# A change to a kernel

A Trainium2 kernel in raw Bass. Each change is traced through the code before it is run; then its result is given, and at the end why.

## The inputs

From the reference program:

~~~python
D_MODEL = 1024
BATCH = 1
SEQ = 512
DEPTH = 1
D_MIX = D_MODEL
ATTN_WIDTH = D_MIX // 2
SSM_WIDTH = D_MIX - ATTN_WIDTH
QK_NOPE_DIM = 128
QK_ROPE_DIM = 64
V_HEAD_DIM = 128
N_ATTN_HEADS = ATTN_WIDTH // V_HEAD_DIM
Q_RANK = D_MODEL // 4
KV_RANK = D_MODEL // 8
ROPE_THETA = 10000.0
Q_BLOCK = 128
SSM_GROUP_CH = 16
SSM_GROUPS = SSM_WIDTH // SSM_GROUP_CH
SSM_STATE = 64
DT_MIN = 1e-3
DT_MAX = 1e-1
EPS = 1e-6
SPLITS = (Q_RANK, KV_RANK, QK_ROPE_DIM, ATTN_WIDTH, SSM_WIDTH, SSM_WIDTH)
D_IN = sum(SPLITS)
DEPTH_2 = 2
HEAD_DIM = 64
N_NSA_HEADS = 8
N_NSA_KV = 2
NSA_GROUP = N_NSA_HEADS // N_NSA_KV
N_FOX_HEADS = 8
MIX_WIDTH = (N_NSA_HEADS + N_FOX_HEADS) * HEAD_DIM
N_BRANCH = 3
CMP_LEN = 32
CMP_STRIDE = 16
CMP_HIDDEN = 256
SEL_BLOCK = 64
SEL_TOPK = 16
WINDOW = 512
SEL_Q_BLOCK = 32
ROPE_THETA_2 = 500000.0
ROPE_DIMS = HEAD_DIM // 4
D_FF = 4 * D_MODEL
NORM_EPS = 1e-6
NEG_INF = -1e30
FORCED_SCORE = 1e4
NSA_Q_COLS = N_NSA_HEADS * HEAD_DIM
def setup_inputs(seed=0):
    out = dict(first_inputs(seed))
    for name, value in second_inputs(seed + 1).items():
        if name != "x":
            out[name + "_2"] = value
    return out
def setup_inputs(seed=0):
    import zlib
    import numpy as np
    out = dict(_drawn_inputs(seed))
    spreads = {}
    factors = {'s5_lam_re': 200.0,
     'b_glu': 8.0,
     'b_nsa_gate_2': 36.326,
     'cmp_pos_k_2': 8.0,
     'cmp_b1_k_2': 64.0,
     'cmp_b2_k_2': 200.0,
     'cmp_b1_v_2': 8.0,
     'cmp_b2_v_2': 6.528,
     's5_lam_im': 24.896,
     's5_log_dt': 26.168,
     's5_b_re': 34.376,
     's5_b_im': 34.432,
     's5_c_re': 34.008,
     's5_c_im': 34.472}
    for name, (base, spread) in spreads.items():
        noise = np.random.default_rng([zlib.crc32(name.encode()), seed]).standard_normal(out[name].shape)
        drawn = base * np.exp(spread * noise) if base else spread * noise
        out[name] = __import__('jax').numpy.asarray(drawn.astype(out[name].dtype))
    for name, factor in factors.items():
        out[name] = (out[name] * factor).astype(out[name].dtype)
    return out
~~~

## The kernel

This version passes the check below. Parts that the changes do not touch are left out, as marked.

~~~python
from contextlib import ExitStack
from collections import namedtuple
import numpy as np
import concourse.bass as bass
from concourse import mybir
F32 = mybir.dt.float32
F32R = mybir.dt.float32r
I32 = mybir.dt.int32
ALU = mybir.AluOpType
ACT = mybir.ActivationFunctionType
AX_X = mybir.AxisListType.X
P = 128
SEQ = 512
D = 1024
# ... lines 15 to 26 left out
HD = 64
# ... lines 28 to 40 left out
NPJ, NPM = 24, 6
FG, NG = 8, NF // 8
J_OUT, J_MLP = NPJ, NPJ + KD
# ... lines 44 to 146 left out
def build(nc, a, out, first=True, second=True):
    names = (
        "x_in0 x_in1 x_in2 x_in3 rows_in consts_in small_in postgain_in wring0 wring1 wring2 wring3 wring4 wring5 wring6 wring7 "
        "cols_ps cols_ready const_set "
        "sq rstd xn xT x_gained x_hi hT w_hi w_lo x_new out_ps post_sq post_y post_rstd "
        "proj proj_sb perm rot rot_cos gate_e gate "
# ... lines 153 to 160 left out
    with ExitStack() as ctx:
        sem = namedtuple("Semaphores", names)(*[ctx.enter_context(nc.semaphore("s_" + n)) for n in names])
# ... lines 163 to 166 left out
        psum = ctx.enter_context(nc.psum_tensor("ps", [P, 8, 512], F32))
        ps = [psum[:, b, :] for b in range(8)]
# ... lines 169 to 173 left out
        ident, swap2 = sb("ident", P), sb("swap2", P)
        tri, cos2, sin2 = sb("tri", SEQ), sb("cos2", SEQ), sb("sin2", SEQ)
# ... lines 176 to 178 left out
        postg = sb("postg", D)
# ... lines 180 to 192 left out
        mn, rs, rg = sb("mn", 4), sb("rs", NU), sb("rg", 3, 8)
        cmn, csum = sb("cmn", NH), sb("csum", NH)
        BIGW = 28672
        at_BIG = nc.sbuf_base
        BIG = sb("BIG", BIGW)
        def parts(name, byte, *free):
            return nc.alloc_sbuf_tensor_at(name, [P, *free], F32R, offset=byte)
        HT_R, WR_R = parts("HT_R", at_HT, KD, SEQ), parts("WR_R", at_WR, NS, 1024)
        def carve(at, *shape):
            n = int(np.prod(shape))
            assert at + n <= BIGW, (at, n)
            v = BIG[:, at:at + n]
            if len(shape) == 2:
                v = v.rearrange("p (a b) -> p a b", b=shape[1])
            if len(shape) == 3:
                v = v.rearrange("p (a b c) -> p a b c", b=shape[1], c=shape[2])
            return v
        qT, qrT = carve(0, 4, SEQ), carve(2048, 4, SEQ)
        ksT, kwT = carve(4096, 2, SEQ), carve(5120, 2, SEQ)
        fq, fk = carve(6144, NH, SEQ), carve(10240, NH, SEQ)
        vn, fv = carve(14336, T, 256), carve(15360, T, 512)
        U_HI = [parts(f"U_HI{i}", at_BIG + 4 * n, 1792) for i, n in enumerate((0, 1792, 24576))]
        U_LO = [parts(f"U_LO{i}", at_BIG + 4 * n, 1792) for i, n in enumerate((4096, 5888, 26368))]
        U_ALL = [BIG[:, n:n + 1792] for n in (4096, 5888, 26368)]
        A21_ = carve(3584, 2, 256)
        uT_hi, uT_lo = parts("uT_hi", at_BIG, FG, SEQ), parts("uT_lo", at_BIG + 4 * 4096, FG, SEQ)
        Y = carve(8192, T, D)
        A0 = 21504
        xn = carve(A0, 2, D)
        junk = carve(A0 + 2048, D)
        relu = [carve(7680, SEQ), nc.alloc_sbuf_tensor_at("relu1", [P, SEQ], F32, offset=at_ff + 4 * 1024)[:]]
        UP_HI = [parts("UP_HI0", at_ff, 1024), parts("UP_HI1", at_postg, 1024)]
        H11, H2 = ([parts(f"{n}{i}", at_BIG + 4 * (at + w * i), w) for i in range(2)] for n, at, w in (("H11", 28160, 256), ("H2", 14336, 512)))
        T_ALL = [carve(12288, 1024), carve(15360, 1024)]
        quarter = lambda t, half: Y[:, 2 * t:2 * t + 2, 512 * half:512 * half + 512]
        Z = [carve(A0, 2, 512), quarter(0, 0), quarter(1, 0), quarter(0, 1), quarter(1, 1), carve(A0 + 1024, 2, 512), carve(A0 + 2048, 2, 512)]
        HL_IN = [carve(17408, KD, SEQ), parts("HL_IN", at_BIG + 4 * 17408, KD, SEQ)]
        HL_MLP = [carve(17408, KD, SEQ), parts("HL_MLP", at_BIG + 4 * 17408, KD, SEQ)]
        WH_FIRST = parts("WH_FIRST", at_BIG + 4 * 6144, 8, 1024)
        WH_LAST = parts("WH_LAST", at_BIG + 4 * (A0 + 3072), 4, 1024)
        WH_MLP = [parts(f"WH_MLP{i}", at_BIG + 4 * n, 1024) for i, n in enumerate((12288, 13312, 15360, 16384))]
        WH_N1 = parts("WH_N1", at_BIG + 4 * (A0 + 4608), 4, 2, 288)
        WH_OUT = parts("WH_OUT", at_BIG, 6, 1024)
        WH_OUT6, WH_OUT7 = parts("WH_OUT6", at_BIG + 4 * 14336, 1024), parts("WH_OUT7", at_BIG + 4 * 6144, 1024)
        HL_MIX = [carve(17408, KD, SEQ), parts("HL_MIX", at_BIG + 4 * 17408, KD, SEQ)]
# ... lines 238 to 243 stand in the diff
        E = [carve(A0 + 5120, LP, 2 * NCMP), carve(A0 + 5120 + LP * 2 * NCMP, LP, 2 * NCMP)]
        PR = [carve(A0 + 3072, 2, SEQ), carve(A0 + 4096, 2, SEQ), carve(A0, 2, SEQ)]
        PT = carve(A0 + 5120, 4, SEQ)
        CS, CP = carve(A0, NH, 32), carve(A0 + 256, KVG, P)
        CX = carve(A0 + 512, KVG, P)
        CO = carve(A0 + 1024, NH // 2, SEQ)
        R_PRE1, R_QN, R_KVN, R_AO, R_SO = 0, 8, 10, 11, 15
        R_NORM, R_B1, R_POS, R_B2K, R_BF = 19, 51, 59, 123, 125
        def t_blocks(w, n):
            return w.rearrange("(k p) c -> p k c", p=P)[:, :, n[0]:n[1]]
        def down_count(l, half, i):
            return 8 * l + 4 * half + i + 1
        def step_done(l, n):
            return 7 * (NSTEP * l + n + 1)
        units = []
        def unit(name, slots, pieces, sema, value):
            units.append(Unit(name, slots, pieces, (sema, value)))
        def colblock(name, w, c, n, sema, value):
            unit(name, 1, [((0, n), t_blocks(w, (c, c + n)))], sema, value)
        def quad(name, pieces, sema, value):
            unit(name, 4, pieces, sema, value)
        if first:
            one_units(a, unit, colblock, quad, t_blocks, sem)
        B1 = int(first)
        if second:
            for l in range(DEPTH):
                w = a["w_in_2"][l]
                at = 0
                pieces = []
                for c, n in ((C_VS, P), (C_VW, P), (C_GATE, NGATE), (C_FF, 8)):
                    pieces.append(((at, n), t_blocks(w, (c, c + n))))
                    at += n
                pj = lambda n: NPJ * l + n + 1
                quad(f"n1_{l}", pieces, sem.proj, pj(3))
                for i, c in enumerate((C_KC, C_VC, C_KS, C_KW)):
                    colblock(f"t{4 + i}_{l}", w, c, P, sem.proj, pj(4 + i))
                for i, kind in enumerate("kv"):
                    w1 = a[f"cmp_w1_{kind}_2"][l]
                    unit(f"w1{kind}_{l}", 4, [(None, w1.rearrange("(k p) c -> p k c", p=P))], sem.hid_ps, 2 * l + i + 1)
                for i in range(4):
                    colblock(f"t{8 + i}_{l}", w, C_Q + P * i, P, sem.proj, pj(8 + i))
                quad(f"n2_{l}", [((0, 512), t_blocks(w, (C_FV, C_FV + 512)))], sem.proj, pj(15))
                for i in range(8):
                    colblock(f"t{16 + i}_{l}", w, C_FQ + P * i, P, sem.proj, pj(16 + i))
                for half in range(2):
                    quad(f"wo{half}_{l}", [((0, 512), t_blocks(a["w_out_2"][l], (512 * half, 512 * half + 512)))], sem.out_ps,
                         8 * (B1 + l) + 6 + 2 * half)
                def up_unit(f):
                    colblock(f"up{f}_{l}", a["w_up_2"][l], P * f, P, sem.up_ps, NF * l + f + 1)
                def step_units(d, sweep):
                    for i in range(2):
# ... lines 295 to 299 left out
                        unit(f"st{n}_{l}", 1, pieces, sem.prod, step_done(l, n))
# ... lines 301 to 310 left out
                for half in range(2):
                    for i in range(4):
                        f = F_PLAIN + 2 * i
                        wd = a["w_down_2"][l][P * f:P * f + 2 * P, 512 * half:512 * half + 512]
                        unit(f"dn{4 * half + i}_{l}", 1, [(None, wd.rearrange("(k p) c -> p k c", p=P))],
# ... lines 316 to 337 left out
        def split_of(j):
# ... lines 339 to 342 left out
            if j < NPJ:
                return f"t{j}", 0, None
            return f"wo{(j - J_OUT) // 4}", (j - J_OUT) % 4, None
        def parts_of(l, j):
            name, i, width = split_of(j)
            u = by_name[f"{name}_{l}"]
            if j < NPJ:
# ... lines 350 to 356 left out
        def split_hi(act, l, j):
            u, hi, lo, whole = parts_of(l, j)
            act.wait_ge(wring[u.slot], u.landed)
            if 8 <= j < 12:
                act.wait_ge(sem.proj, NPJ * l + 4)
            elif 12 <= j < 16:
                act.wait_ge(sem.proj, NPJ * l + j - 7)
            elif 20 <= j < NPJ:
                act.wait_ge(sem.proj, NPJ * l + j - 3)
# ... lines 366 to 370 left out
        def split(pe, l, j):
            pe.wait_ge(sem.w_lo, NSPLIT * l + j + 1)
            _, hi, lo, _ = parts_of(l, j)
            return hi, lo
        def up_parts(l, f):
            u = by_name[f"up{f}_{l}"]
            hi = WH_MLP[f] if f < 4 else UP_HI[f % 2]
            return u, hi[:], WR_R[:, u.slot, :], WR[:, u.slot, :]
        def up_hi(act, l, f):
            u, hi, lo, whole = up_parts(l, f)
            act.wait_ge(wring[u.slot], u.landed)
            if f == 5:
                act.wait_ge(sem.post_y, 8 * (B1 + 2 * l + 1))
# ... lines 384 to 390 left out
        def down_parts(l, i):
            u = by_name[f"dn{i}_{l}"]
# ... lines 393 to 405 left out
        def set_free(queue, l, n):
            if n < 2:
                queue.wait_ge(sem.up_ps, NF * l + 2 * n + 2)
            else:
                queue.wait_ge(sem.prod, step_done(l, n - 2))
        def step_hi(act, l, n):
            u, i = by_name[f"st{n}_{l}"], n % 2
# ... lines 413 to 418 left out
        def step_sums(dve, l, n):
            u, t = by_name[f"st{n}_{l}"], T_ALL[n % 2]
# ... lines 421 to 426 left out
        def step_lo(dve, l, n):
            u, i = by_name[f"st{n}_{l}"], n % 2
# ... lines 429 to 437 left out
        def step_right(l, n, b):
            u, i = by_name[f"st{n}_{l}"], n % 2
# ... lines 440 to 481 left out
        def norm_evacuate_one(engine, queue, t, half):
            i = 2 * t + half
            queue.wait_ge(sem.xT, i + 1)
# ... lines 485 to 506 left out
        def norm_hi(act, v, low, t):
            for i in (2 * t, 2 * t + 1):
                hi, _, whole = norm_parts(low, i)
# ... lines 510 to 543 left out
        def post_gained(dve, w, e):
# ... lines 545 to 548 left out
            nc.vector.tensor_tensor(Y[:, t, 512 * half:512 * half + 512], ps[post_bank(w, t, half)][:],
                                    postg[:, 512 * half:512 * half + 512], ALU.mult).then_inc(sem.post_y, 1)
        def post_add(dve, w, t):
            dve.wait_ge(sem.post_rstd, T * w + t + 1)
            dve.wait_ge(sem.post_y, 8 * w + order_of(w).index((t, 1)) + 1)
# ... lines 554 to 620 left out
        def dve_link(ins, eng=nc.vector):
            chains["dve"] += 1
            ins.then_inc(sem.dve_chain, 1)
            eng.wait_ge(sem.dve_chain, chains["dve"])
# ... lines 625 to 632 left out
        if first:
# ... lines 634 to 636 left out
            ZN = postg[:].rearrange("p (a n) -> p a n", a=2)
# ... lines 638 to 661 left out
            C8, S8 = (v[:].rearrange("p (g n) -> p g n", n=L) for v in (cos2, sin2))
# ... lines 663 to 1523 left out
        PAIRS = [(kind, j) for j in range(NH // 2) for kind in ("sel", "win")] + [("fox", j) for j in range(NH // 2)]
        def score_parts(l):
            return (3 * H1 + 1 if first else 0) + 6 * l
        def group_of(u):
            pair = u // 4
            return pair // 2 if pair < NH else pair - NH // 2
        def last_unit(group):
            return 8 * group + 7 if group < NH // 2 else 4 * (group + NH // 2) + 3
        def q_of(kind, h, t):
            tok = slice(P * t, P * t + P)
            if kind == "fox":
                return fq[0:HD + 2, h, tok]
            o = HD * (h % 2)
            return qrT[o:o + HD, h // 2, tok]
        def k_of(kind, h, n):
            if kind == "fox":
                return fk[0:HD + 2, h, 0:n]
            o = HD * (h % 2)
            return {"sel": ksT, "win": kwT}[kind][o:o + HD, h // 4, 0:n]
        def v_of(kind, h, b):
            if kind == "fox":
                return fv[:, b, HD * h:HD * h + HD]
            o = {"sel": 0, "win": P}[kind] + HD * (h // 4)
            return vn[:, b, o:o + HD]
        t_of = lambda u: T - 1 - u % 4
        def two_pe(pe, l):
            v = 1 + 2 * l
            w0 = B1 + 2 * l
            def bank_free(n):
                if n >= 8:
                    pe.wait_ge(sem.proj_sb, NPJ * l + n - 3)
            def wide_product(bank, j, low, tok=slice(0, SEQ)):
                w = split(pe, l, j)
                for k in range(KD):
                    last = product(bank[:, tok], [v[:, P * k:P * k + P] for v in w],
                                   [v[:, k, tok] for v in (HT_R, low[1])], k == 0, k == KD - 1)
                return last
            def natural(n, t, name, width):
                bank_free(n)
                for k in range(KD):
                    w = split(pe, l, (0 if name == "n1" else 12) + k // 2)
                    if name != "n1":
                        w = [v.rearrange("p (k c) -> p k c", c=512) for v in w]
                    x = [v[:, k, P * t:P * t + P] for v in (HT_R, HL_IN[1])]
                    last = product(proj_bank(n)[:, 0:width], x, [v[:, k % 2, :] for v in w], k == 0, k == KD - 1)
                last.then_inc(sem.proj, 1)
# ... lines 1570 to 1582 stand in the diff
                    pe.wait_ge(sem.cs_o, T * l)
                wv = block_of(f"w1{'kv'[i]}_{l}", pe, CMP_HID)
                for j in range(2):
                    for k in range(LP):
                        last = nc.tensor.matmul(ps[6 + i][:, 64 * j:64 * j + 2 * NCMP], wv[:, k, P * j:P * j + P],
                                                E[i][:, k, :], start=(k == 0), stop=(k == LP - 1))
                last.then_inc(sem.hid_ps, 1)
            def compressed():
                pe.wait_ge(sem.hid, 4 * l + 2)
                for j in range(2):
                    last = nc.tensor.matmul(ps[6][:, 0:2 * NCMP], w2k[:, l, j, :], hidk[:, j, 0:2 * NCMP],
                                            start=(j == 0), stop=(j == 1))
                last.then_inc(sem.kc_ps, 1)
                pe.wait_ge(sem.hid_rep, l + 1)
                for g in range(KVG):
                    for j in range(2):
                        last = nc.tensor.matmul(ps[7][:, HD * g:HD * g + HD], hidr[:, j, g, :, :].rearrange("p r n -> p (r n)"),
                                                w2v[:, l, j, :], start=(j == 0), stop=(j == 1))
                last.then_inc(sem.vc_ps, 1)
            def forget_transpose():
                pe.wait_ge(sem.proj_sb, NPJ * l + 4)
                if l:
                    pe.wait_ge(sem.vc, l)
                for t in range(T):
                    last = nc.tensor.transpose(ps[7][0:8, P * t:P * t + P], gf[:, t, NGATE:NGATE + 8], ident[:])
                last.then_inc(sem.ff_T, 1)
            def cmp_scores(t):
                if t == 0:
                    pe.wait_ge(sem.kc, l + 1)
                    pe.wait_ge(sem.rot, NPM * (l + 1))
                else:
                    pe.wait_ge(sem.cs_p, T * l + t)
                for j in range(4):
                    last = nc.tensor.matmul(ps[4][:, HD * j:HD * j + HD], qT[:, j, P * t:P * t + P],
                                            kcBD[:, j // 2, :, :].rearrange("p o n -> p (o n)"), start=True, stop=True)
                last.then_inc(sem.cs_ps, 1)
            def cmp_transpose(t):
                pe.wait_ge(sem.cs_p, T * l + t + 1)
                if t:
                    pe.wait_ge(sem.cs_pT, T * l + t)
                for g in range(KVG):
                    last = nc.tensor.transpose(ps[5][:, P * g:P * g + P], CP[:, g, :], ident[:])
                last.then_inc(sem.cs_pT_ps, 1)
            def cmp_values(t):
                pe.wait_ge(sem.cs_pT, T * l + t + 1)
                if t == 0:
                    pe.wait_ge(sem.vc, l + 1)
                    pe.wait_ge(sem.kc, l + 1)
                else:
                    pe.wait_ge(sem.cs_o, T * l + t)
                for j in range(NH // 2):
                    h = 2 * (j % 2)
                    last = nc.tensor.matmul(ps[6][:, P * j:P * j + P], vBD[:, j // 2, h:h + 2, :].rearrange("p h d -> p (h d)"),
                                            CX[:, j // 2, :], start=True, stop=True)
                last.then_inc(sem.cs_o_ps, 1)
            for n in range(4):
                pe.wait_ge(sem.hT, 8 * v + 2 * n + 2)
                natural(n, n, "n1", 288)
                if n < 2:
                    norm_transpose(pe, v, n + 2)
            transposed(4)
            transposed(5)
# ... lines 1645 to 1667 stand in the diff
                if t < T:
                    cmp_scores(t)
                if 1 <= t <= T:
                    cmp_transpose(t - 1)
                if 2 <= t <= T + 1:
                    cmp_values(t - 2)
            def scores(u):
                kind, j = PAIRS[u // 4]
                t = t_of(u)
                if u == 0:
                    pe.wait_ge(sem.rot, NPM * (l + 1))
                    pe.wait_ge(sem.proj_sb, NPJ * l + 22)
                elif u == 1:
                    pe.wait_ge(sem.proj_sb, NPJ * (l + 1))
                elif u == 4 * NH:
                    pe.wait_ge(sem.aug_ones, l + 1)
                    pe.wait_ge(sem.ff_rows, 32 * (l + 1))
                if u < 4 * NH:
                    if u % 8 == 0:
                        pe.wait_ge(sem.score_lo, score_parts(l) + 3 + u // 8)
                    m, n, tok = ("sel", "win").index(kind), max(P * (t + 1), 256), slice(P * t, P * t + P)
                    for o in range(2):
                        if u >= 2:
                            pe.wait_ge(sem.s_exp, NU * l + 2 * (u - 2) + o + 1)
                        nc.tensor.matmul(s_bank(u, o)[:, 0:n], Q_HL[2 * j + o][:, tok], K_HI[m][:, j // 2, 0:n], start=True, stop=False)
                    for o in range(2):
                        nc.tensor.matmul(s_bank(u, o)[:, 0:n], Q_HL[2 * j + o][HD:P, tok], K_LO[2 * m + j // 2][HD:P, 0:n],
                                         start=False, stop=True).then_inc(sem.s_ps, 1)
                    return
                for o in range(2):
                    if u >= 2:
                        pe.wait_ge(sem.s_exp, NU * l + 2 * (u - 2) + o + 1)
                    h = 2 * j + o
                    nc.tensor.matmul(s_bank(u, o)[:, 0:P * (t + 1)], q_of(kind, h, t), k_of(kind, h, P * (t + 1)),
                                     start=True, stop=True).then_inc(sem.s_ps, 1)
            def turned_copied(u):
                pe.wait_ge((sem.pT_dve, sem.pT_act)[u % 2], NU2 // 2 * l + u // 2 + 1)
            def probabilities_turn(u):
                if u == 0:
                    pe.wait_ge(sem.cs_o, T * (l + 1))
                if u:
                    turned_copied(u - 1)
                for o in range(2):
                    pe.wait_ge(sem.p_scaled, NU * l + 2 * u + o + 1)
                    for b in range(t_of(u) + 1):
# ... lines 1713 to 1756 left out
            def up(f, tok=slice(0, SEQ)):
                pe.wait_ge(sem.w_lo, NSPLIT * l + up_number(f) + 1)
                _, hi, lo, _ = up_parts(l, f)
# ... lines 1760 to 1823 left out
            def down_right(i, half):
                pe.wait_ge(sem.w_lo, NSPLIT * l + J_DOWN + 4 * half + i // 2 + 1)
                _, hi, lo, _ = down_parts(l, 4 * half + i // 2)
# ... lines 1827 to 1854 left out
        def two_act(act, l, post_gain):
            v = 1 + 2 * l
            w0 = B1 + 2 * l
# ... lines 1858 to 1861 left out
            def evacuate(n):
                act.wait_ge(sem.proj, NPJ * l + n + 1)
# ... lines 1864 to 1872 left out
                elif n < 8:
                    last = copy(kraw[:, n - 6, :], src[:])
                elif n < 12:
                    last = copy(qT[:, n - 8, :], src[:], -SCALE2)
# ... lines 1877 to 1882 left out
                last.then_inc(sem.proj_sb, 1)
            def k_hi(m):
                act.wait_ge(sem.rot, NPM * l + m + 1)
                for g in range(KVG):
                    for o in range(2):
                        last = copy(K_HI[m][HD * o:HD * o + HD, g, :], kraw[HD * g:HD * g + HD, m, :])
                last.then_inc(sem.score_hi, 1)
            def q_hi(j):
                if j == 0:
                    act.wait_ge(sem.rot, NPM * (l + 1))
# ... lines 1893 to 1895 left out
                if j == 3:
                    act.wait_ge(sem.post_y, 8 * w0)
# ... lines 1898 to 1959 left out
            for u in range(NU2 + 4):
# ... lines 1961 to 1978 left out
                if u == 36:
                    act.wait_ge(sem.s_ps, NU * l + 4 * NH * 2)
                    post_gain(w0, a["g_post_mix_2"][l:l + 1, :])
# ... lines 1982 to 1987 left out
            mix_to_norm_act(act, w0, mixed(B1 + l), HL_MLP, lambda i: up_hi(act, l, i))
# ... lines 1989 to 2036 left out
                unit_done(c + 1)
                if d + 1 < NST:
                    pair_hi(2 * d + 2)
                up_hi(act, l, c + 3)
                if d + 1 < NST:
                    pair_hi_sums(2 * d + 2)
            for f in range(F_PLAIN + 2, NF):
                unit_done(f)
                if f + 2 < NF:
                    up_hi(act, l, f + 2)
                else:
                    down_hi(act, l, 2 * (f + 2 - NF))
                    down_hi(act, l, 2 * (f + 2 - NF) + 1)
            post_gain(w0 + 1, a["g_post_mlp_2"][l:l + 1, :])
            for i in range(4, 8):
                down_hi(act, l, i)
            summed = lambda e: (sem.mlp_sum, 8 * l + e + 1)
            q = lambda e: post_square(act, w0 + 1, e, summed)
            if l + 1 == DEPTH:
                for e in range(8):
                    q(e)
                return
            squares = lambda t: norm_square(act, v + 2, t, (sem.x_new, T * (w0 + 1) + t + 1))
            for e in range(4):
                q(e)
            q(4)
            split_hi(act, l + 1, 0)
            split_hi(act, l + 1, 1)
            squares(0)
            q(5)
            split_hi(act, l + 1, 2)
            split_hi(act, l + 1, 3)
            squares(1)
            q(6)
            norm_hi(act, v + 2, HL_IN, 0)
            squares(2)
            q(7)
            norm_hi(act, v + 2, HL_IN, 1)
            squares(3)
            norm_hi(act, v + 2, HL_IN, 2)
            norm_hi(act, v + 2, HL_IN, 3)
        proj_bank = lambda n: ps[n % 4 + (4 if n < 4 else 0)]
        def two_dve(dve, l):
            v = 1 + 2 * l
            w0 = B1 + 2 * l
# ... lines 2082 to 2089 stand in the diff
                else:
                    last = nc.vector.tensor_tensor(qrT[:, m - 2, :], rcos[:, m % 2, :], rsin[:, m % 2, :], ALU.add)
                last.then_inc(sem.rot, 1)
            def k_lo(m):
                dve.wait_ge(sem.score_hi, score_parts(l) + m + 1)
                for g in range(KVG):
                    mine = slice(HD * g, HD * g + HD)
                    last = nc.vector.tensor_tensor(K_LO[2 * m + g][HD:P, :], kraw[mine, m, :], K_HI[m][mine, g, :].bitcast(F32), ALU.subtract)
                last.then_inc(sem.score_lo, 1)
            def q_lo(j):
                even, odd = Q_HL[2 * j], Q_HL[2 * j + 1]
                dve.wait_ge(sem.score_hi, score_parts(l) + 3 + j)
                nc.vector.tensor_tensor(even[0:HD, :], qrT[0:HD, j, :], even[0:HD, :].bitcast(F32), ALU.subtract)
                nc.vector.tensor_tensor(odd[0:HD, :], qrT[HD:P, j, :], odd[HD:P, :].bitcast(F32), ALU.subtract).then_inc(sem.score_lo, 1)
            def hidden_repeated():
                dve.wait_ge(sem.hid, 4 * l + 4)
                for j in range(2):
                    last = nc.vector.tensor_copy(hidr[:, j, :, :, :], hidv[:, j, :, None, :].to_broadcast([P, KVG, 4, 32]))
                last.then_inc(sem.hid_rep, 1)
            def compressed():
                dve.wait_ge(sem.kc_ps, l + 1)
                for o in range(2):
                    r = slice(HD * o, HD * o + HD)
                    last = nc.vector.tensor_scalar(kcBD[r, :, o, 0:NCMP], ps[6][r, 0:2 * NCMP].rearrange("p (g n) -> p g n", g=KVG),
                                                   cols[r, R_B2K + l:R_B2K + l + 1], None, ALU.add)
                last.then_inc(sem.kc, 1)
                dve.wait_ge(sem.vc_ps, l + 1)
                for i in range(4):
                    r = slice(32 * i, 32 * i + 32)
                    last = nc.vector.tensor_tensor(vBD[r, :, i, :], ps[7][r, 0:P].rearrange("p (g d) -> p g d", g=KVG),
                                                   b2v[r, l, None, :].to_broadcast([32, KVG, HD]), ALU.add)
                last.then_inc(sem.vc, 1)
            def cmp_softmax(t):
                dve.wait_ge(sem.cs_ps, T * l + t + 1)
                if t:
                    dve.wait_ge(sem.cs_pT_ps, T * l + t)
                dve_link(nc.vector.tensor_tensor(CS, ps[4][:, 0:256].rearrange("p (h n) -> p h n", n=32),
                                                 cmask[:, t, None, :].to_broadcast([P, NH, 32]), ALU.add))
                dve_link(nc.vector.tensor_reduce(cmn[:], CS, AX_X, ALU.min))
                nc.vector.tensor_tensor(CS, cmn[:, :, None].to_broadcast([P, NH, 32]), CS, ALU.subtract)\
                    .then_inc(sem.cs_exp, 1)
                dve.wait_ge(sem.cs_exp, 2 * (T * l + t) + 2)
                pv = CP.rearrange("p g (h n) -> p (g h) n", n=32)
                dve_link(nc.vector.tensor_reduce(csum[:], pv, AX_X, ALU.add))
                dve_link(nc.vector.reciprocal(csum[:], csum[:]))
# ... lines 2135 to 2145 left out
            dve.wait_ge(sem.proj_sb, NPJ * l + 4)
# ... lines 2147 to 2230 left out
            mix_to_norm_dve(dve, w0, HL_MLP, lambda i: up_lo(dve, l, i))
# ... lines 2232 to 2273 left out
            dve_link(plus(2, 6))
            up_lo(dve, l, F_PLAIN + 6)
            dve_link(plus(4, 6))
            up_lo(dve, l, F_PLAIN + 7)
            for i in range(8):
                down_lo(dve, l, i)
                if i == 5:
                    add_outputs(dve, l, 0, range(T))
            w = w0 + 1
            for e in range(4):
                post_gained(dve, w, e)
            if l + 1 == DEPTH:
                for t in range(T):
                    add_outputs(dve, l, 1, [t])
                    post_gained(dve, w, 4 + t)
                    post_add(dve, w, t)
                return
            add_outputs(dve, l, 1, [0])
            post_gained(dve, w, 4)
            split_lo(dve, l + 1, 0)
            split_lo(dve, l + 1, 1)
            post_add(dve, w, 0)
            add_outputs(dve, l, 1, [1])
            norm_scale(dve, v + 2, 0)
            post_gained(dve, w, 5)
            post_add(dve, w, 1)
            split_lo(dve, l + 1, 2)
            split_lo(dve, l + 1, 3)
            add_outputs(dve, l, 1, [2])
            norm_scale(dve, v + 2, 1)
            norm_evacuate(dve, v + 2, 0, HL_IN)
            post_gained(dve, w, 6)
            post_add(dve, w, 2)
            add_outputs(dve, l, 1, [3])
            norm_evacuate(dve, v + 2, 1, HL_IN)
            norm_scale(dve, v + 2, 2)
            post_gained(dve, w, 7)
            post_add(dve, w, 3)
            norm_evacuate(dve, v + 2, 2, HL_IN)
            norm_scale(dve, v + 2, 3)
            norm_evacuate(dve, v + 2, 3, HL_IN)
        def add_outputs(dve, l, half, tiles):
            for t in tiles:
                dve.wait_ge(sem.down, down_count(l, half, t if half else 3))
                bank, y = ps[in_bank(t, half)][:], Y[:, t, 512 * half:512 * half + 512]
                nc.vector.tensor_tensor(bank, bank, y, ALU.add).then_inc(sem.mlp_sum, 1)
# ... lines 2320 to 2325 stand in the diff
                for g in range(KVG):
                    src = window(X2[i], g)
                    last = nc.gpsimd.tensor_tensor(E[i][:, :, NCMP * g:NCMP * g + NCMP], src,
                                                   cols[:, r0:r0 + LP, None].to_broadcast([P, LP, NCMP]), ALU.add)
                last.then_inc(sem.cmp_E, 1)
            for m in range(NPM):
                pool.wait_ge(sem.proj_sb, NPJ * l + 7 + m)
                if m >= 2:
                    pool.wait_ge(sem.rot, NPM * l + m - 1)
                src = kraw[:, m, :] if m < 2 else qT[:, m - 2, :]
                nc.gpsimd.tensor_tensor(rcos[:, m % 2, :], src, cos2[:], ALU.mult).then_inc(sem.rot_cos, 1)
            pool.wait_ge(sem.proj, NPJ * l + 16)
            pool.wait_ge(sem.rot_cos, NPM * (l + 1))
            nc.gpsimd.memset(fq[HD:HD + 2, :, :], 1.0)
            nc.gpsimd.memset(fk[HD:HD + 2, :, :], 1.0).then_inc(sem.aug_ones, 1)
            pool.wait_ge(sem.aug_ones, l + 1)
            def scale_unit(u):
                kind, j = PAIRS[u // 4]
                t = t_of(u)
                pool.wait_ge(sem.p_factor, NU2 * l + u + 1)
                w = P * (t + 1)
                for o in range(2):
                    i = 3 * (2 * j + o) + (1 if kind == "sel" else 2)
                    g = ones[:, 0:1] if kind == "fox" else gate[:, t, i:i + 1]
                    nc.gpsimd.tensor_scalar(PR[u % 3][:, o, 0:w], PR[u % 3][:, o, 0:w], rg[:, u % 3, o:o + 1], g, ALU.mult, ALU.mult)\
                        .then_inc(sem.p_scaled, 1)
            def mix_lo(k):
                pool.wait_ge(sem.mixT_hi, KD * l + k + 1)
                nc.gpsimd.tensor_tensor(HL_MIX[1][:, k, :], HL_MIX[0][:, k, :], HT_R[:, k, :].bitcast(F32), ALU.subtract)\
                    .then_inc(sem.mixT_lo, 1)
            for u in range(NU2):
                scale_unit(u)
                if u in MIX_LO:
                    mix_lo(MIX_LO.index(u))
            for k in range(len(MIX_LO), KD):
                mix_lo(k)
            mix_to_norm_pool(pool, w0, HL_MLP)
            for p in range(NPAIR):
                part = lambda i: U_ALL[p % 3][:, 256 * i:256 * i + 256]
                pool.wait_ge(sem.u_act, N_ACT * l + 5 * p + 3)
                pool_link(nc.gpsimd.tensor_tensor(part(S1), A21_[:, p % 2, :], part(A22), ALU.add))
                pool_link(nc.gpsimd.tensor_tensor(part(S2), part(S1), part(A11), ALU.subtract))
                nc.gpsimd.tensor_tensor(part(S3), part(A11), A21_[:, p % 2, :], ALU.subtract)
                nc.gpsimd.tensor_tensor(part(S4), part(A12), part(S2), ALU.subtract).then_inc(sem.u_pool, 1)
                pool.wait_ge(sem.u_pool, N_POOL * l + 3 * p + 1)
                for n, cols_ in enumerate((slice(0, 768), slice(768, 1792))):
# ... lines 2372 to 2381 left out
            if l + 1 == DEPTH:
                for t in range(T):
                    post_factor(pool, w0 + 1, t)
                return
            post_factor(pool, w0 + 1, 0)
            norm_rstd(pool, v + 2, 0)
            post_factor(pool, w0 + 1, 1)
            norm_rstd(pool, v + 2, 1)
            post_factor(pool, w0 + 1, 2)
            norm_lo(pool, v + 2, HL_IN, 0)
            norm_rstd(pool, v + 2, 2)
            post_factor(pool, w0 + 1, 3)
# ... lines 2394 to 2399 left out
            ap = [list(d) for d in v.ap]
            return bass.AP(v.tensor, v.offset, [ap[0], [2, LP], [CMP_STRIDE, NCMP]])
        OUT_SPLITS = [38, 39, 41, 42, 44, 45, 47]
        MIX_HI = [14, 22, 30, 37, 43, 46, 50]
        MIX_LO = [16, 24, 32, 39, 45]
        s_bank = lambda u, o: ps[2 * (u % 2) + o]
        o_bank = lambda group: ps[6 + group % 2]
        vectors1, vectors2 = [], []
        if first:
            vectors1 += [(R_PRE1, a["pre_norm_g"][0]), (R_QN, a["q_norm_g"][0]), (R_KVN, a["kv_norm_g"][0]),
                        (R_AO, a["attn_out_g"][0]), (R_SO, a["ssm_out_g"][0])]
        for l in range(DEPTH):
            vectors2 += [(R_NORM + 16 * l, a["g_pre_mix_2"][l]), (R_NORM + 16 * l + 8, a["g_pre_mlp_2"][l]),
                        (R_B1 + 2 * l, a["cmp_b1_k_2"][l]), (R_B1 + 4 + 2 * l, a["cmp_b1_v_2"][l]),
                        (R_POS + LP * l, a["cmp_pos_k_2"][l].rearrange("(k o) d -> (k o d)", o=2)),
                        (R_POS + 32 + LP * l, a["cmp_pos_v_2"][l].rearrange("(k o) d -> (k o d)", o=2))]
        late = [(cos2[:], a["c_cos2"]), (sin2[:], a["c_sin2"])]
        small = [(swap2[:], a["c_swap2"]), (tri[:], a["c_tri"]),
                 (cmask[:], a["c_cmask"].rearrange("p (t n) -> p t n", t=T)), (valid[:], a["c_valid"])]
        for l in range(DEPTH):
            small += [(gbias[:, l, :], a["b_nsa_gate_2"][l:l + 1, :].to_broadcast([P, NGATE])),
                      (b2v[:, l, :], a["cmp_b2_v_2"][l:l + 1, :].to_broadcast([P, HD])),
                      (w2k[:, l, :, 0:HD], a["cmp_w2_k_2"][l].rearrange("(j p) d -> p j d", p=P)),
                      (w2k[:, l, :, HD:P], a["cmp_w2_k_2"][l].rearrange("(j p) d -> p j d", p=P)),
                      (w2v[:, l, :, :], a["cmp_w2_v_2"][l].rearrange("(j p) d -> p j d", p=P))]
        N_ROWS1, N_EARLY = 16 * len(vectors1), 16 * len(small) + 16
        N_SMALL = N_EARLY + 16 * len(late)
        N_ROWS = N_ROWS1 + 16 * (len(vectors2) + 3)
        def turn_rows(pe):
            pe.wait_ge(sem.rows_in, N_ROWS)
            nc.tensor.transpose(ps[5][:, 0:ROWS], rows[:], ident[:]).then_inc(sem.cols_ps, 1)
        def copy_cols(dve):
            dve.wait_ge(sem.cols_ps, B1 + 1)
            nc.vector.tensor_copy(cols[:, R_NORM:ROWS], ps[5][:, R_NORM:ROWS]).then_inc(sem.cols_ready, 1)
            dve.wait_ge(sem.cols_ready, B1 + 1)
        def load_rows(queue, rows_, vectors):
            for r, src in vectors:
                k = src.shape[0] // P
                queue.dma_start(rows_[r:r + k, :], src.rearrange("(k p) -> k p", p=P)).then_inc(sem.rows_in, 16)
        def load_small(queue):
            queue.wait_ge(sem.rows_in, N_ROWS1)
            queue.wait_ge(sem.const_set, 6)
            load_rows(queue, rows, vectors2)
            for o in range(2):
                queue.dma_start(rows[R_B2K:R_B2K + DEPTH, HD * o:HD * o + HD], a["cmp_b2_k_2"][0:DEPTH, :]).then_inc(sem.rows_in, 16)
# ... lines 2445 to 2450 stand in the diff
            for t in range(T):
                sp.dma_start(X[:, t, :], a["x"][P * t:P * t + P, :]).then_inc(x_in[t], 16)
            if first:
                one_params_dma(sp)
            for u in units:
                if u.name == "za":
                    one_bc_dma(sp, 0)
                    load_small(sp)
                    sp.dma_start(POS, a["positions"].to_broadcast([P, SEQ])).then_inc(sem.small_in, 16)
                    one_bc_dma(sp, 1)
                if u.name == "ga":
                    one_bc_dma(sp, 2)
                if u.name == "uq":
                    one_bc_dma(sp, 3)
                if u.name == "glu":
                    sp.wait_ge(sem.small_in, N_EARLY)
                    sp.wait_ge(sem.turned, 4 * NQ)
                    for dst, src in late:
                        sp.dma_start(dst, src).then_inc(sem.small_in, 16)
                for s, n in u.free:
                    sp.wait_ge(s, n)
                for where, src in u.pieces:
                    dst = slots(u)
                    if where is not None:
                        width = 512 if u.slots == 4 else P
                    if where is not None and where[0] == "q":
                        _, c, h, n = where
                        dst = dst[:, c:c + h * n].rearrange("p (h n) -> p h n", h=h)
                    elif where is not None and where[0] == "s":
                        dst = dst[:, where[1]:where[1] + 512].rearrange("p (h c) -> p h c", h=2)
                    elif where is not None:
                        dst = dst.rearrange("p (k c) -> p k c", c=width)[:, 0:src.shape[1], where[0]:where[0] + where[1]]
                    elif len(src.shape) == 3:
                        dst = dst.rearrange("p (k c) -> p k c", c=src.shape[2])[:, 0:src.shape[1], :]
# ... lines 2485 to 2490 stand in the diff
            nc.gpsimd.memset(neghalf[:], -0.5).then_inc(sem.const_set, 1)
            nc.gpsimd.memset(rows[:], 0.0).then_inc(sem.const_set, 1)
            nc.gpsimd.memset(ones[:], 1.0).then_inc(sem.const_set, 1)
            nc.gpsimd.memset(kcBD[:], 0.0).then_inc(sem.const_set, 1)
            nc.gpsimd.memset(vBD[:], 0.0).then_inc(sem.const_set, 1)
            nc.gpsimd.memset(hidv[:], 0.0).then_inc(sem.const_set, 1)
            pool.wait_ge(sem.const_set, 6)
            if first:
                one_pool(pool)
            if second:
                pool.wait_ge(sem.cols_ready, B1 + 1)
                pool.wait_ge(sem.small_in, N_SMALL)
                for l in range(DEPTH):
                    two_pool(pool, l)
        @block.scalar
        def _(act):
            act.dma_start(ident[:], a["c_ident"]).then_inc(sem.consts_in, 16)
            def post_gain(w, src):
                if w:
                    act.wait_ge(sem.post_y, 8 * w)
                act.dma_start(postg[:], src.to_broadcast([P, D])).then_inc(sem.postgain_in, 16)
            if first:
                load_rows(act, rows1, vectors1)
                one_act(act, post_gain)
            if second:
                act.wait_ge(sem.cols_ready, B1 + 1)
                act.wait_ge(sem.small_in, N_SMALL)
                for l in range(DEPTH):
                    two_act(act, l, post_gain)
            n = (B1 + 2 * DEPTH if second else 1)
            for t in range(T):
                act.wait_ge(sem.x_new, T * (n - 1) + t + 1)
                act.dma_start(out[P * t:P * t + P, :], X[:, t, :]).then_inc(sem.out_done, 16)
        @block.tensor
        def _(pe):
            pe.wait_ge(sem.consts_in, 16)
            pe.wait_ge(sem.const_set, 6)
            if first:
                pe.wait_ge(sem.rows_in, N_ROWS1)
                nc.tensor.transpose(ps[7][:, 0:R_NORM], rows1[:], ident[0:R_NORM, 0:R_NORM]).then_inc(sem.cols_ps, 1)
            else:
                turn_rows(pe)
            if first:
                one_pe(pe)
            if second:
# ... lines 2536 to 2539 left out
        def _(dve):
            dve.wait_ge(sem.const_set, 6)
# ... lines 2542 to 2576 left out
~~~

## The check

Each version is built for the chip and then run in the instruction-level simulator with its race detector on. The run must end, and the outputs must be finite and agree with the reference within bounds. A version can fail by a data race, a semaphore race, a deadlock, NaN or inf, wrong values, a read of memory that it has not written, or a refusal by the build. The simulator fills memory that was never written with NaN and refuses most reads of bytes that still belong to an earlier tile.

## Change 1, to the kernel above

~~~diff
--- before.py
+++ after.py
@@ -238,6 +238,7 @@
         K_HI = [parts(f"K_HI{i}", at_BIG + 4 * (4096 + 1024 * i), 2, SEQ) for i in range(2)]
         K_LO = [parts(f"K_LO{i}", at, SEQ) for i, at in enumerate((at_ff, at_ff + 2048, at_ff + 4096, at_hidr))]
         Q_HL = [parts(f"Q_HL{i}", at, SEQ) for i, at in enumerate([at_BIG + 2048 * n for n in (0, 1, 2, 3, 4, 5, 6)] + [at_postg])]
+        PERM = postg[:].rearrange("p (i n) -> p i n", i=2)
         junk2 = carve(A0 + 4096, 512)
         kraw, rcos, rsin = carve(A0, 2, SEQ), carve(A0 + 1024, 2, SEQ), carve(A0 + 2048, 2, SEQ)
         X2 = [carve(A0 + 3072, 2, SEQ), carve(A0 + 4096, 2, SEQ)]
@@ -1570,13 +1571,6 @@
             def transposed(n):
                 bank_free(n)
                 wide_product(proj_bank(n), n, HL_IN).then_inc(sem.proj, 1)
-            def permute(m):
-                n = 6 + m
-                pe.wait_ge(sem.proj_sb, NPJ * l + n + 1)
-                if m >= 2:
-                    pe.wait_ge(sem.rot, NPM * l + m - 1)
-                src = kraw[:, m, :] if m < 2 else qT[:, m - 2, :]
-                nc.tensor.matmul(ps[4 + m % 2][:], swap2[:], src, start=True, stop=True).then_inc(sem.perm, 1)
             def hidden(i):
                 pe.wait_ge(sem.cmp_E, 2 * l + i + 1)
                 if l:
@@ -1645,23 +1639,16 @@
             forget_transpose()
             transposed(6)
             transposed(7)
-            permute(0)
             hidden(0)
             pe.wait_ge(sem.ff_z, l + 1)
             hidden(1)
-            permute(1)
             transposed(8)
             transposed(9)
-            permute(2)
             compressed()
             transposed(10)
-            permute(3)
             transposed(11)
-            permute(4)
             for n in range(12, 16):
                 natural(n, n - 12, "n2", 512)
-                if n == 12:
-                    permute(5)
             for n in range(16, 24):
                 transposed(n)
                 t = n - 16
@@ -2082,8 +2069,8 @@
             for j in range(4, 8):
                 split_lo(dve, l, j)
             def rotate(m):
-                dve.wait_ge(sem.perm, NPM * l + m + 1)
-                dve_link(nc.vector.tensor_tensor(rsin[:, m % 2, :], ps[4 + m % 2][:], sin2[:], ALU.mult))
+                dve.wait_ge(sem.perm, 64 * (NPM * l + m + 1))
+                dve_link(nc.vector.tensor_tensor(rsin[:, m % 2, :], PERM[:, m % 2, :], sin2[:], ALU.mult))
                 dve.wait_ge(sem.rot_cos, NPM * l + m + 1)
                 if m < 2:
                     last = nc.vector.tensor_tensor(kraw[:, m, :], rcos[:, m % 2, :], rsin[:, m % 2, :], ALU.add)
@@ -2320,6 +2307,8 @@
         def two_pool(pool, l):
             v = 1 + 2 * l
             w0 = B1 + 2 * l
+            pool.wait_ge(sem.post_y, 8 * w0)
+            nc.gpsimd.memset(postg[:], 0.0).then_inc(sem.const_set, 1)
             for i in range(2):
                 pool.wait_ge(sem.proj_sb, NPJ * l + 5 + i)
                 r0 = R_POS + 32 * i + LP * l
@@ -2445,6 +2434,17 @@
             queue.dma_start(rows[R_BF:R_BF + DEPTH, 0:8], a["b_forget_2"][0:DEPTH, :]).then_inc(sem.rows_in, 16)
             for dst, src in small:
                 queue.dma_start(dst, src).then_inc(sem.small_in, 16)
+        def swap_rows(queue, l, m):
+            queue.wait_ge(sem.proj_sb, NPJ * l + 7 + m)
+            if m < 2:
+                queue.wait_ge(sem.const_set, 7 + l)
+            else:
+                queue.wait_ge(sem.rot, NPM * l + m - 1)
+            src = kraw[:, m, :] if m < 2 else qT[:, m - 2, :]
+            for r in (0, HD):
+                for i in (0, 8):
+                    queue.dma_start(PERM[r + i:r + i + 8, m % 2, :], src[r + 8 - i:r + 16 - i, :]).then_inc(sem.perm, 16)
+        SWAP_AT = {"w1k": (0,), "w1v": (1,), "t16": (2,), "t17": (3,), "t18": (4,), "t19": (5,)}
         block = ctx.enter_context(nc.Block())
         @block.sync
         def _(sp):
@@ -2485,6 +2485,9 @@
                     else:
                         dst = dst[:, 0:src.shape[1]]
                     sp.dma_start(dst, src).then_inc(wring[u.slot], 16)
+                name, _, l = u.name.partition("_")
+                for m in SWAP_AT.get(name, ()):
+                    swap_rows(sp, int(l), m)
             sp.wait_ge(sem.out_done, 16 * T)
         @block.gpsimd
         def _(pool):
~~~

### Trace

1. The hunks in order.
 - A view `PERM` is laid over `postg` as [128, 2, 512].
 - `permute` is removed from PE: a matmul into `ps[4 + m % 2]`, with waits on `proj_sb` and `rot`.
 - Its six calls go.
 - `rotate` waits on `sem.perm` at `64 * (NPM * l + m + 1)` and reads `PERM[:, m % 2, :]` instead of PSUM.
 - `two_pool` begins with a wait on `post_y` and a memset of `postg` that increments `const_set`.
 - `swap_rows` issues four 8-row DMAs per m, each adding 16 to `perm`; `SWAP_AT` places them after six units.
 - The sync loop calls it.

2. Size and coverage of `PERM`. `postg` is `sb("postg", D)`, 1024 fp32 per partition, so [2, 512] fits exactly. For r = 0, i = 0, rows 0–7 receive source rows 8–15; for i = 8, rows 8–15 receive rows 0–7; r = 64 repeats it. Rows 16–63 and 80–127 are never written by a DMA, but the memset covers them, and `queue.wait_ge(sem.const_set, 7 + l)` for m < 2 orders the DMAs behind it. The contents and signs of `c_swap2` and `c_sin2` are not printed, so equality with the old product cannot be settled from the lines.

3. Does the memset hit live gains? `pool.wait_ge(sem.post_y, 8 * w0)` is 8 for l = 0 and, with `first`, 24 for l = 1. Each `post_gained` read increments `post_y` once, so every read by the earlier norms has finished. The increments come from DVE work that needs nothing from this `two_pool` call, so no cycle forms there.

4. Is `const_set` ambiguous? The six initial increments come first, and Pool itself waits for 6 before `one_pool`. The seventh follows that wait, so it cannot stand in for one of the six. Value 8 for layer 1 comes a whole layer later. This one closes.

5. Other tenants of `postg`. `Q_HL[7]` sits at `at_postg`; `q_hi(0)` waits `sem.rot, NPM * (l + 1)`, after all six rotations have read `PERM`, and `q_hi(3)` follows on the same engine. The gain load at `u == 36` waits for the s_ps count of all sel and win scores. `UP_HI[1]` is written later still. No overlap found.

6. Sources. For m = 0 the wait is `proj_sb` NPJ*l + 7, the evacuation of n = 6 into `kraw[:, 0, :]`; for m = 1 it is +8; for m = 2 it is +9, when `qT[:, 0, :]` has been written; for m = 5 it is +12. These equal the old PE waits. For m >= 2, `rot` NPM*l + m − 1 shows that rotation m − 2 has read the half of `PERM` being reused.

7. Removed PE waits. `permute` carried `proj_sb` +7 to +12 and `rot` up to +4. Bank 4 is next written by `cmp_scores(0)`, which waits `rot` NPM*(l+1); bank 5 by `cmp_transpose`, after `cs_p`. `hidden` uses banks 6 and 7, and `forget_transpose` already waited `proj_sb` NPJ*l + 4. Projections from n = 8 have `bank_free`. Nothing is uncovered.

8. Could the sync queue deadlock? `swap_rows(0)` after w1k needs t6, loaded earlier. m = 2 after t16 needs `rot` +1; m = 5 after t19 needs `rot` +4 and `proj_sb` +12 (t11). The loads t8–t11 and n2 precede t16 in `units`. A cycle would form if DVE were to split a later unit before an earlier rotation; those DVE lines are left out, and the printed order shows no such cycle.

9. Does the `perm` wait identify its own DMAs? For l = 0, m = 0, SP issues four DMAs, total 64, and `rotate(0)` waits for 64. SP then handles w1v: its `u.free` waits, its load, and `swap_rows(1)`. The waits of `swap_rows(1)` are `proj_sb` 8 and `const_set` 7; neither includes `perm` 64 nor `rot` 1. `proj_sb` 8 comes from evacuating n = 7, whose product needs only weights and hT in the printed code. The releases of units before w1v are `proj` counts of t-blocks and the like, not rotations. So the DMAs of m = 0 and m = 1 may be in flight together on one semaphore.

10. Does queue order save it? The Trainium skill's DMA page says that completion is not FIFO per issuing engine, and that two in-flight DMAs sharing a semaphore can let a wait for the earlier one pass on the later one's increments. With 48 from m = 0 and 16 from m = 1, `perm` reads 64 and `rotate(0)` is released while 8 rows of `PERM[:, 0, :]` are unwritten. Then `rotate(0)` may also write `kraw[:, 0, :]` in place while the slow DMA still reads it.

11. Middle and last trips. m = 3 waits for `rot` 2, which leaves m = 2 in flight against the wait at 192. m = 5 waits for `rot` 4, so m = 4 and m = 5 overlap against 320. The final wait at 384 has all of its layer's increments accounted for.

12. Contrast with shared DMA counters elsewhere: `load_small` waits `rows_in` N_ROWS1 before adding to it, the late loads wait `small_in` N_EARLY, and `x_in` is one semaphore per tile. `perm` lacks such a step.

13. Operand legality: the DMAs touch SBUF only, Pool writes SBUF, and DVE reads two SBUF inputs that both start at partition 0. No refusal is visible.

14. Weighing: buffers and PSUM banks appear ordered by count, and the one clear fault is the `perm` counter shared by successive unordered DMA groups. It should be met first at the wait for 64 in `rotate(0)` as a semaphore race, with the data race on `PERM` or `kraw` as its consequence. The remaining doubt is whether unprinted ACT or DVE lines order the groups.

Verdict before the run: it fails with a semaphore race (chance of passing: 17 in 100).

### Result

The version failed with a semaphore race.

~~~text
SemaphoreRace: SP (I-269) increments semaphore 135:s_perm from 64 to 80 and is not ordered after DVE (I-15838)'s wait for it >= 64, which can be met by SP (I-258) (incremented it to 16), SP (I-259) (incremented it to 32), SP (I-260) (incremented it to 48), SP (I-261) (incremented it to 64) and also by SP (I-259) (incremented it to 32), SP (I-260) (incremented it to 48), SP (I-261) (incremented it to 64) and this update: on hardware the wait may pass after either.
~~~

## Trying a fix

Steps 9 to 11 found this fault: I-269 takes `s_perm` from 64 to 80, the first add of group m = 1, beside `rotate(0)`'s wait for 64, met by I-258 to I-261. Each group must be issued only after its predecessors have fully landed; a wait in `swap_rows` covers every group.

~~~diff
--- before.py
+++ after.py
@@ -2437,4 +2437,5 @@
         def swap_rows(queue, l, m):
             queue.wait_ge(sem.proj_sb, NPJ * l + 7 + m)
+            queue.wait_ge(sem.perm, 64 * (NPM * l + m))
             if m < 2:
                 queue.wait_ge(sem.const_set, 7 + l)
~~~

Before group m the counter can hold only 64 * (NPM * l + m), all of it landed, so later increments follow those that `rotate` counted. The new wait needs only DMAs already issued by SP, so it closes no cycle by itself. The risks left are a left-out DVE order that makes `swap_rows` block a needed weight load, and signs in `c_swap2` that a plain row swap would lose. Both seem less likely than not. Chance of passing: 77 in 100.

The patched version passed the check.

The run confirms that the added wait cures the race, that no deadlock follows, and that the row swap gives agreeing values; the patched version was not run on a chip. SP now holds each group, and every weight load queued behind it, until the previous group has landed. That gives up the overlap of neighbouring groups, which one semaphore per half of `PERM` would keep. No other printed place needed the wait. The try's "must" is stricter than the rule: a group may also be issued once `rotate`'s wait for the group before it has passed.

## Why change 1 failed

An increment that a wait does not count is safe if it is ordered after that wait, or after the increments that the wait counted; this rule is the race detector's. Before the change PE made every `perm` increment from in-order matmuls, so each followed those already counted. On a chip, which was not tried, the Trainium skill's DMA page gives the harm: completion is not FIFO per issuing engine, so `rotate(0)` could read stale rows.

The trace in hindsight. Steps 9 and 10 decided it, and they hold. Step 11's later waits recount as 192 and 320 for layer 0, each exposed to the next group in the failing version; the wait at 256, which the step does not name, is exposed in the same way.

The patched version keeps the swap and passes, so in the simulator it settles step 2's doubt about the swapped contents and step 8's about a sync-queue cycle. Step 14's doubt, that unprinted lines might order the groups, was settled for group m = 1 by the first message. Steps 8, 9 and 14 leaned partly on left-out lines. The `PERM` or `kraw` race of steps 10 and 14 is a consequence, and goes with the same repair.

To carry over. When groups of DMAs share one counting semaphore, check that each group is issued only after the previous group has fully landed or the consumer's wait for it has passed; protecting the reused buffer half, two groups back, is not enough.
